# A change to a kernel

A Trainium2 kernel in Tile for eight cores. Each change is traced through the code before it is run; then its result is given, and at the end why.

## The inputs

From the reference program:

~~~python
D_MODEL = 1024
BATCH = 1
SEQ = 512
DEPTH = 2
N_MIXERS = 2
HEAD_DIM = 64
N_MIX_HEADS = 12
N_MEM_HEADS = 4
MEM_LEN = 256
D_MIX = N_MIX_HEADS * HEAD_DIM
D_MEM = N_MEM_HEADS * HEAD_DIM
D_CAT = D_MIX + D_MEM
D_FF = -(-8 * D_MODEL // (3 * 256)) * 256
N_REL_BUCKETS = 32
REL_MAX_EXACT = 16
REL_MAX_DIST = 2048
Q_BLOCK = 128
NSA_KV_HEADS = 2
NSA_GROUP = N_MIX_HEADS // NSA_KV_HEADS
CMP_LEN = 32
CMP_STRIDE = 16
CMP_HIDDEN = 256
SEL_BLOCK = 64
N_SEL = 16
WINDOW = 512
N_BRANCH = 3
FORCE_BONUS = 1e4
NSA_IN = D_MIX + 6 * NSA_KV_HEADS * HEAD_DIM + N_MIX_HEADS * N_BRANCH + D_MEM
Q_LORA = 256
KV_LORA = 128
IDX_HEADS = 8
IDX_DIM = 64
DSA_TOPK = 256
DSA_IN = Q_LORA + KV_LORA + IDX_DIM + IDX_HEADS + D_MEM
N_NSA_LAYERS = (DEPTH + 1) // 2
N_DSA_LAYERS = DEPTH // 2
NEG = -1e30
EPS = 1e-6
kernel_name = 'hybrid_nsa_dsa_memory_trunk'
~~~

The reference program's inputs, by name, type and shape, before any split over the cores:

~~~text
x: bfloat16 [1, 512, 1024]
mem: bfloat16 [1, 256, 1024]
rel_bias: bfloat16 [32, 12]
norm_mix: bfloat16 [2, 1024]
norm_ffn: bfloat16 [2, 1024]
norm_mem: bfloat16 [2, 1024]
w_mem_kv: bfloat16 [2, 1024, 512]
w_out: bfloat16 [2, 1024, 1024]
ffn_gate: bfloat16 [2, 1024, 2816]
ffn_up: bfloat16 [2, 1024, 2816]
ffn_down: bfloat16 [2, 2816, 1024]
nsa_w_in: bfloat16 [1, 1024, 1828]
nsa_gate_b: bfloat16 [1, 36]
nsa_cmp_pos_k: bfloat16 [1, 32, 64]
nsa_cmp_pos_v: bfloat16 [1, 32, 64]
nsa_cmp_k_w1: bfloat16 [1, 2048, 256]
nsa_cmp_k_b1: bfloat16 [1, 256]
nsa_cmp_k_w2: bfloat16 [1, 256, 64]
nsa_cmp_k_b2: bfloat16 [1, 64]
nsa_cmp_v_w1: bfloat16 [1, 2048, 256]
nsa_cmp_v_b1: bfloat16 [1, 256]
nsa_cmp_v_w2: bfloat16 [1, 256, 64]
nsa_cmp_v_b2: bfloat16 [1, 64]
dsa_w_in: bfloat16 [1, 1024, 712]
dsa_q_norm: bfloat16 [1, 256]
dsa_kv_norm: bfloat16 [1, 128]
dsa_w_q_up: bfloat16 [1, 256, 768]
dsa_w_uk: bfloat16 [1, 128, 12, 64]
dsa_w_uv: bfloat16 [1, 128, 12, 64]
dsa_w_q_idx: bfloat16 [1, 256, 512]
dsa_kidx_norm: bfloat16 [1, 64]
norm_final: bfloat16 [1024]
~~~

## The kernel

This version passes the check below. Parts that the changes do not touch are left out, as marked.

~~~python
import math
import ml_dtypes
import numpy as np
import concourse.bass as bass
from concourse import mybir
F32 = mybir.dt.float32
I32 = mybir.dt.int32
F32R = mybir.dt.float32r
BF = mybir.dt.bfloat16
H16 = mybir.dt.float16
AF = mybir.ActivationFunctionType
ALU = mybir.AluOpType
AX = mybir.AxisListType
NEG = -1e30
EPS = 1e-6
ALL = ("core_a", "core_b", "hbm")
GROUPS = [list(range(8))]
PITCH = 1280
def input_shard_spec():
    return {
        "w_mem_kv": (None, None, ALL),
        "ffn_gate": (None, None, ALL),
# ... lines 23 to 31 left out
def rel_bucket(n):
    if n < 16:
        return n
    v = np.float32(np.log(np.float32(n) / np.float32(16))) / np.float32(math.log(2048 / 16)) * np.float32(16)
    return min(16 + int(v), 31)
def constants():
# ... lines 38 to 47 left out
    tie = np.tile(-np.arange(512, dtype=np.float32) * np.float32(1e-30), (32, 1))
    return c.astype(ml_dtypes.bfloat16), tie
def kernel(tc, ins, outs):
# ... lines 51 to 56 left out
    scr = nc.dram_tensor("bias_scratch", [13, PITCH], BF, kind="Internal")
    import contextlib
    es = contextlib.ExitStack()
    with es:
        sb = es.enter_context(tc.sbuf_pool(name="sb", bufs=1))
        wk = es.enter_context(tc.sbuf_pool(name="wk", bufs=2))
        ps = es.enter_context(tc.psum_pool(name="ps", bufs=1))
        def S(name, shape, dt=H16, tag=None):
            return sb.tile(shape, dt, name=name, tag=tag or name)
        def W(tag, shape, dt=H16, bufs=2):
            return wk.tile(shape, dt, name=tag, tag=tag, bufs=bufs)
        def WA(nm, shape, dt=H16):
            return wk.tile(shape, dt, name=nm, tag="WA", bufs=3)
        def WB(nm, shape, dt=H16):
            return wk.tile(shape, dt, name=nm, tag="WB", bufs=3)
        def P(tag, bufs):
            return ps.tile([128, 512], F32, name="ps" + tag, tag=tag, bufs=bufs)
        def PS_():
            return P("S", 3)
        def PF():
            return P("F", 2)
        def PT():
            return P("T", 2)
        def PM():
            return P("M", 1)
        es.enter_context(tc.manual_schedule())
        pid = nc.sync.partition_id()
        def after(load, ins):
            tc.add_manual_dep(load.ins, ins.ins.name, mybir.DependencyInfo(mybir.DependencyClass.Sync, mybir.DependencyReason.DATA), reason="pace loads")
# ... lines 86 to 103 left out
        def load_norm(eng, n, nm):
            src = ins[nm].rearrange("l (k p) -> (l k) p", p=128) if n < 3 else ins[nm].rearrange("(k p) -> k p", p=128)
            eng.dma_start(out=rows[16 * n:16 * n + src.shape[0], :], in_=src)
        cst = S("cst", [128, 1056], BF)
        xo = S("xo", [64, 1024], BF)
        win = sb.tile([128, 8, 1828], BF, name="win", tag="win")
        wsrc = ins["nsa_w_in"][0].rearrange("(k p) n -> p k n", p=128)
        early = sb.tile([128, 8192], BF, name="early", tag="yrecv")
# ... lines 112 to 117 left out
        B = S("B", [128, 2, 3, 512], BF)
# ... lines 119 to 139 left out
        def loads_b():
            nc.sync.dma_start(out=scr[:, bass.ds(pid * 32, 1024)], in_=gtab[:])
            nc.sync.dma_start(out=win[:, :, 0:384], in_=wsrc[:, :, 0:384])
            nc.sync.dma_start(out=memx, in_=ins["mem"][0].rearrange("(b p) d -> p b d", p=128))
            nc.sync.dma_start(out=wmem, in_=ins["w_mem_kv"].rearrange("l (k p) n -> p l k n", p=128))
# ... lines 145 to 161 left out
        def load_wout(l):
            t = sb.tile([128, 8, 1024], BF, name="wout%d" % l, tag="wout")
            src = ins["w_out"][l].rearrange("(k p) n -> p k n", p=128)
            def piece(a):
                return lambda: nc.sync.dma_start(out=t[:, 2 * a:2 * a + 2, :], in_=src[:, 2 * a:2 * a + 2, :])
            return t, [piece(a) for a in range(4)]
        def load_ffn(l):
            g = sb.tile([128, 8, 352], BF, name="wg%d" % l, tag="wg")
            u = sb.tile([128, 8, 352], BF, name="wu%d" % l, tag="wu")
            d = sb.tile([128, 3, 1024], BF, name="wd%d" % l, tag="wd")
# ... lines 172 to 194 left out
        def load_vecs2():
            p = PM()
            pe.matmul(p[:, 0:24], lhsT=rows[32:56, :], rhs=ident[32:56, 32:56], start=True, stop=True)
            dve.tensor_copy(vecs[:, 32:56], p[:, 0:24])
            pool.tensor_tensor(scmask[:, 0], tie[32:64, 0:256], cm[32:64, :], op=ALU.add)
            pool.tensor_copy(scmask[:, 1], tie[32:64, 0:256])
            pool.tensor_tensor(scmask[:, 2], tie[32:64, 256:512], cm[32:64, :], op=ALU.add)
        def warm(n, bank=PM, src=None):
            p = bank()
            for _ in range(n):
                pe.matmul(p[:], lhsT=(src or cst)[:, 0:128], rhs=(src or cst)[:, 0:512], start=True, stop=True)
        def exchange(dst, src, **kw):
            with tc.collective(replica_groups=GROUPS, shared_outs=[dst], sems=1) as cc:
                inc = cc.remote_dma_broadcast_einops(dst, src, remote_sem=cc.sems[0], **kw)
                cc.wait_inc(cc.sems[0], inc, acquire=[dst])
# ... lines 210 to 217 left out
        def bc(ap2, n):
            return ap2.unsqueeze(2).to_broadcast([ap2.shape[0], ap2.shape[1], n])
# ... lines 220 to 237 left out
        def rsqrt_newton(y, v):
            for _ in newton_steps(y, v):
                pass
        def run(tasks, fillers=()):
            tasks = [(a, g) for a, g in tasks]
            fillers = [(a, g) for a, g in fillers]
            rnd = 0
            while tasks or fillers:
                live = [t for t in tasks if t[0] <= rnd]
                for t in live[::-1] or [None]:
                    if t and next(t[1], tasks) is tasks:
                        tasks.remove(t)
                    for f in [f for f in fillers if f[0] <= rnd]:
                        if next(f[1], fillers) is fillers:
                            fillers.remove(f)
                rnd += 1
        def rstd_of(ss_ap, n, dim, parts=128):
            t = W("rs_t", [128, 64], F32)
            dve.tensor_scalar(t[0:parts, 0:n], ss_ap, 1.0 / dim, EPS, op0=ALU.mult, op1=ALU.add)
            r = W("rs_r", [128, 64], F32)
            rsqrt_newton(r[0:parts, 0:n], t[0:parts, 0:n])
            return r
        def norm_begin(gkey, bank):
            return {"g": nidx[gkey], "sq": WA("sq", [128, 8, 64], F32R), "hg": WB("hg", [128, 8, 64], F32), "p": bank()}
        def norm_part(nm, h_sb, c0, c1):
            act.activation(nm["sq"][:, c0:c1], h_sb[:, c0:c1], AF.Square)
            pool.tensor_tensor(nm["hg"][:, c0:c1], h_sb[:, c0:c1], bc(vecs[:, nm["g"] + c0:nm["g"] + c1], 64), op=ALU.mult)
            for k in range(c0, c1):
                pe.matmul(nm["p"][:, 0:64], lhsT=ones_r[:], rhs=nm["sq"][:, k, :], start=(k == 0), stop=(k == 7))
        def norm_rstd(nm):
            r = rstd_of(nm["p"][:, 0:64], 64, 1024)
            return lambda n: r[:].unsqueeze(1).to_broadcast([128, n, 64])
        def split(src, hi, lo, scale=1.0):
            act.mul(hi, src, scale)
            if len(src.shape) == 4:
                for h in range(src.shape[1]):
                    dve.scalar_tensor_tensor(lo[:, h], in0=src[:, h], scalar=scale, in1=hi[:, h], op0=ALU.mult, op1=ALU.subtract)
            else:
                dve.scalar_tensor_tensor(lo, in0=src, scalar=scale, in1=hi, op0=ALU.mult, op1=ALU.subtract)
        def nat(every, n):
            return every[:, :, n, :].rearrange("p r (h i) -> p h r i", h=2)
        W0 = {}
# ... lines 280 to 283 left out
        def mem_stats():
            ss = W0["ss"] = W("mss", [128, 2], F32)
            junk = early[:, 7168:8192]
            for b in range(2):
                act.activation(junk, memx[:, b, :], AF.Square, accum_out=ss[:, b:b + 1])
# ... lines 289 to 367 left out
        def transpose32(Psb, n, tag="PT32"):
            pt = PT()
            for kb in range(n):
                pe.transpose(pt[:, 128 * kb:128 * kb + 128], Psb[:, 128 * kb:128 * kb + 128], idf[:])
            t = WB(tag, [128, 4, 128], F32)
            act.copy(t[:, 0:n, :], pt[:, 0:128 * n].rearrange("p (k r) -> p k r", r=128))
            return t
        def mem_attend(l, qm, OT, rk, rv):
# ... lines 376 to 385 left out
            for t in range(2):
                act.activation(Pm[:, t, :], p[:, 256 * t:256 * t + 256], AF.Exp, bias=nm[:, t:t + 1], scale=1.0, accum_out=sm[:, t:t + 1])
            rc = W("mrc", [128, 2], F32)
            dve.reciprocal(rc[:], sm[:])
            ds = []
            for t in range(2):
                d = W("diag", [128, 128], H16, bufs=4)
                dve.tensor_scalar(d[:], id16[:], rc[:, t:t + 1], None, op0=ALU.mult)
                ds.append(d)
            yield
            pt = PT()
            for t in range(2):
                for b in range(2):
                    d = ds[t]
                    pe.matmul(pt[:, 128 * (2 * t + b):128 * (2 * t + b) + 128], lhsT=Pm[:, t, 128 * b:128 * b + 128], rhs=d[:], start=True, stop=True)
            PT16 = WB("mPT", [128, 2, 2, 128], H16)
            act.copy(PT16[:], pt[:].rearrange("p (t b r) -> p t b r", t=2, b=2))
            po = PM()
            for hm in range(4):
                st = 64 * (hm % 2)
                t = hm // 2
                for b in range(2):
                    pe.matmul(po[st:st + 64, 64 * t:64 * t + 64], lhsT=rv[:, 4 + hm, 64 * b:64 * b + 64], rhs=PT16[:, t, b, st:st + 64], start=(b == 0), stop=(b == 1))
            act.copy(OT[:, 6:8, :], po[:, 0:128].rearrange("p (t i) -> p t i", t=2))
        def proj_out(OTs, hT, wout, gkey):
            p = PM()
            nm = norm_begin(gkey, PF)
            n = 8 * len(OTs)
            for ch in range(2):
                for c in range(4 * ch, 4 * ch + 4):
                    i = 0
                    for OT in OTs:
                        for k in range(8):
                            pe.matmul(p[:, 64 * c:64 * c + 64], lhsT=wout[:, k, 128 * c:128 * c + 128], rhs=OT[:, k, :], start=(i == 0), stop=(i == n - 1))
                            i += 1
                cs = slice(4 * ch, 4 * ch + 4)
                dve.tensor_tensor(hT[:, cs], hT[:, cs], p[:, 256 * ch:256 * ch + 256].rearrange("p (c i) -> p c i", c=4), op=ALU.add)
            for ch in range(2):
                norm_part(nm, hT, 4 * ch, 4 * ch + 4)
            return nm
        ffn_gates = []
        YP = ((0, 4), (4, 6), (6, 8))
        def ffn(l, hT, wts, nm):
            wg, wu, wd = wts
            np_ = 2 if l == 0 else 1
            hs = [W("hn", [128, 8, 64], H16) for _ in range(np_)]
            ev = sb.tile([128, 8192], H16, name="ev%d" % l, tag="ev")
            warm(17)
            rb = norm_rstd(nm)
            hg = nm["hg"]
            def hi(kh):
                cs = slice(4 * kh, 4 * kh + 4)
                return lambda: dve.tensor_tensor(hs[0][:, cs], hg[:, cs], rb(4), op=ALU.mult)
            def lo():
                dve.tensor_tensor(hg[:], hg[:], rb(8), op=ALU.mult)
                dve.tensor_tensor(hs[1][:], hg[:], hs[0][:], op=ALU.subtract)
            ag = dict(repeat="R p f -> S p R f")
            evp = [ev[:, 2048 * kh:2048 * kh + 2048].rearrange("p (r k i) -> p r k i", r=8, k=4) for kh in range(2)]
            parts = [(evp[kh].rearrange("p r k i -> p r (k i)"), hs[0][:, 4 * kh:4 * kh + 4].rearrange("p k i -> p (k i)"), ag, hi(kh)) for kh in range(2)]
            if l == 0:
                evl = ev[:, 4096:8192].rearrange("p (r k i) -> p r k i", r=8, k=8)
                parts.append((evl.rearrange("p r k i -> p r (k i)"), hs[1][:].rearrange("p k i -> p (k i)"), ag, lo))
            exchanges(parts)
            srcs = [[evp[0][:, :, k, :] for k in range(4)], [evp[1][:, :, k, :] for k in range(4)]]
            if l == 0:
                srcs.append([evl[:, :, k, :] for k in range(8)])
            acts = [sb.tile([128, 3, 512], H16, name="act%d_%d" % (l, i), tag="actT%d" % i) for i in range(np_)]
            ms = [128, 128, 96]
            pgs = [[PS_(), PS_()], [PS_(), PF()], [PT(), PT()]]
            for i, src in enumerate(srcs):
                for t in range(3):
                    m = ms[t]
                    for w, p in ((wg, pgs[t][0]), (wu, pgs[t][1])):
                        for kk, x in enumerate(src):
                            k = 4 * i + kk if i < 2 else kk
                            mm = pe.matmul(p[0:m, :], lhsT=w[:, k, 128 * t:128 * t + m], rhs=x, start=(i == 0 and kk == 0), stop=(i == len(srcs) - 1 and k == 7))
                            if i == len(srcs) - 1 and t == 0 and kk == 0 and w is wg:
                                ffn_gates.append(mm)
            for t in range(3):
                m = ms[t]
                pg, pu = pgs[t]
                th = WA("th", [128, 512], F32)
                act.activation(th[0:m, :], pg[0:m, :], AF.Tanh, scale=0.5)
                gs = WB("gs", [128, 512], F32)
                dve.scalar_tensor_tensor(gs[0:m, :], in0=th[0:m, :], scalar=1.0, in1=pg[0:m, :], op0=ALU.add, op1=ALU.mult)
                if np_ == 1:
                    dve.scalar_tensor_tensor(acts[0][0:m, t, :], in0=gs[0:m, :], scalar=0.5, in1=pu[0:m, :], op0=ALU.mult, op1=ALU.mult)
                else:
                    dve.scalar_tensor_tensor(gs[0:m, :], in0=gs[0:m, :], scalar=0.5, in1=pu[0:m, :], op0=ALU.mult, op1=ALU.mult)
                    act.copy(acts[0][0:m, t, :], gs[0:m, :])
                    pool.tensor_tensor(acts[1][0:m, t, :], gs[0:m, :], acts[0][0:m, t, :], op=ALU.subtract)
            ys = sb.tile([128, 4096], F32, name="ys%d" % l, tag="ev")
            yr = sb.tile([128, 4608], F32, name="yr%d" % l, tag="yrecv")
            ysend, yrecv = [], []
            so = ro = 0
            for n, (a, b) in enumerate(YP):
                f32 = l == 0 and n > 0
                nh = 2 if l == 0 and n == 0 else 1
                w = 64 * nh * (b - a) if f32 else 32 * nh * (b - a)
                nr = 9 if f32 else 8
# ... lines 486 to 530 left out
        warm(4, src=wtile)
# ... lines 532 to 538 left out
        hT = S("hT", [128, 8, 64], F32)
# ... lines 540 to 557 left out
        def rbc(n):
            return rs0[:].unsqueeze(1).to_broadcast([128, n, 64])
# ... lines 560 to 568 left out
        pack = sb.tile([128, 4096], F32, name="pack", tag="ev")
# ... lines 570 to 600 left out
        def g_q():
# ... lines 602 to 609 left out
            for e in range(2):
                st = slice(64 * e, 64 * e + 64)
                ot = slice(64 - 64 * e, 128 - 64 * e)
                act.copy(Q1[st, :, e:12:2, :], q32[st].rearrange("p j (h i) -> p h j i", h=2))
                pool.tensor_copy(Q1[ot, :, e:12:2, :], Q1[st, :, e:12:2, :])
# ... lines 615 to 619 left out
        gates = S("gates", [128, 2, 3, 3], F32)
        def g_gates():
            pr = PF()
            pe.matmul(pr[0:64, 0:1], lhsT=rs0[0:1, :], rhs=ones_f[0:1, 0:1], start=True, stop=True)
            i = 0
            for xx in (xn, xl):
                for k in range(8):
                    pe.matmul(pr[0:64, 64:100], lhsT=xx[:, k, :], rhs=win[:, k, 1536:1572], start=(i == 0), stop=(i == 15))
                    i += 1
            for t in range(2):
                proj(pr[:, 128 + 64 * t:192 + 64 * t], 1572 + 128 * t, 128)
            yield
            rc = W("rc64", [64, 1], F32)
            dve.tensor_copy(rc[:], pr[0:64, 0:1])
            yield
            dve.scalar_tensor_tensor(gl[:], in0=pr[0:64, 64:100], scalar=rc[:], in1=gb[:], op0=ALU.mult, op1=ALU.add)
            qm = W("qm32", [128, 2, 64], F32, bufs=1)
            dve.scalar_tensor_tensor(qm[:], in0=pr[:, 128:256].rearrange("p (j i) -> p j i", j=2), scalar=0.125, in1=rbc(2), op0=ALU.mult, op1=ALU.mult)
            yield
            act.activation(gl[:], gl[:], AF.Tanh, scale=0.5)
            yield
            dve.tensor_scalar(gl[:], gl[:], 0.5, 0.5, op0=ALU.mult, op1=ALU.add)
            yield
            for h in range(2):
                for hh in range(4):
                    pool.tensor_copy(gates[32 * hh:32 * hh + 32, h], gl[32 * h:32 * h + 32, :].rearrange("p (t a b) -> p t a b", t=3, a=4)[:, :, hh, :])
            for e in range(2):
                st = slice(64 * e, 64 * e + 64)
                ot = slice(64 - 64 * e, 128 - 64 * e)
                act.copy(Qm1[st, e:4:2, :], qm[st])
                yield
                dve.tensor_tensor(Qm2[st, e:4:2, :], qm[st], Qm1[st, e:4:2, :], op=ALU.subtract)
                pool.tensor_copy(Qm1[ot, e:4:2, :], Qm1[st, e:4:2, :])
                pool.tensor_copy(Qm2[ot, e:4:2, :], Qm2[st, e:4:2, :])
                yield
        Vt = [S("V%d" % br, [128, 4, 128], F32) for br in range(2)]
        cr = S("cr", [128, 8, 64], F32)
        kc = S("kc", [128, 2, 31])
        vc = S("vc", [31, 128], F32)
        PcT = sb.tile([31, 6, 128], F32, name="PcT", tag="PcT")
        o32 = S("o32", [128, 6, 64], F32)
        csum = W("csum", [128, 6], F32)
        def g_values():
            for br in range(2):
                vn = WB("vn", [128, 512], F32)
                dve.tensor_copy(vn[:].rearrange("p (h r i) -> p h r i", h=2, r=8), vr[:, :, br, :].rearrange("p r (h i) -> p h r i", h=2))
                yield
                pt = PT()
                for kb in range(4):
                    pe.transpose(pt[:, 128 * kb:128 * kb + 128], vn[:, 128 * kb:128 * kb + 128], idf[:])
                yield
                act.copy(Vt[br][:], pt[:].rearrange("p (k d) -> p k d", k=4))
                yield
        def g_compress():
            for h in range(2):
                src = kvr[:, :, 4:8, :].rearrange("p r n (g x) -> p r (n g) x", g=2)[:, :, :, 16 * h:16 * h + 16]
                (pool if h else dve).tensor_copy(rawN[:, :, h], src.rearrange("p r n x -> p n r x"))
            yield
            yield
            p = PF()
            pe.matmul(p[:, 0:48], lhsT=rows2[:], rhs=ident[0:48, 0:48], start=True, stop=True)
            yield
            dve.tensor_copy(posT[:], p[:, 0:32])
            dve.tensor_copy(vec2[:], p[:, 32:38])
            pool.tensor_copy(w2f[:], w2[:])
            cs = W("cs", [128, 64], F32)
            pool.memset(cs[:], 0.0)
            yield
            rawF = rawN.rearrange("p n h r x -> p n (h r x)")
            p = PF()
            for kv in range(2):
                o = p[32 * kv:32 * kv + 32, 0:62].rearrange("p (g n) -> p g n", g=2)
                for hl in range(2):
                    n0 = 4 * hl + 2 * kv
                    for m in range(16):
                        pe.matmul(o, lhsT=w1[:, kv, m, :], rhs=rawF[:, n0:n0 + 2, m:m + 241:8], start=(m == 0 and hl == 0), stop=(m == 15 and hl == 1))
                    yield
                for m in range(16):
                    pe.matmul(p[32 * kv:32 * kv + 32, 64:65], lhsT=w1[:, kv, m, :], rhs=posT[:, 16 * kv + m:16 * kv + m + 1], start=(m == 0), stop=(m == 15))
            cb = W("cb", [64, 1], F32)
            dve.tensor_tensor(cb[:], p[0:64, 64:65], vec2[0:64, 5:6], op=ALU.add)
            yield
            u = W("cu", [64, 62], F32)
            dve.tensor_scalar(u[:], p[0:64, 0:62], cb[:], None, op0=ALU.add)
            yield
            t1 = W("ct1", [64, 62], F32)
            dve.tensor_tensor(t1[:], u[:], u[:], op=ALU.mult)
            yield
            dve.tensor_scalar(t1[:], t1[:], 0.044715, 1.0, op0=ALU.mult, op1=ALU.add)
            yield
            dve.tensor_tensor(t1[:], t1[:], u[:], op=ALU.mult)
            yield
            t2 = W("ct2", [64, 62], F32)
            act.activation(t2[:], t1[:], AF.Tanh, scale=math.sqrt(2.0 / math.pi))
            yield
            dve.scalar_tensor_tensor(t1[:], in0=t2[:], scalar=1.0, in1=u[:], op0=ALU.add, op1=ALU.mult)
            yield
            hc = W("hc", [64, 62], F32)
            dve.tensor_scalar(hc[:], t1[:], 0.5, None, op0=ALU.mult)
            yield
            p = PF()
            pe.matmul(p[:, 0:62], lhsT=w2f[:], rhs=hc[:], start=True, stop=True)
            yield
            act.copy(cs[:, 0:62], p[:, 0:62])
            exchange(cr[:], cs[:], repeat="R p f -> S p R f")
        PARTS = {0: [(0, 0, 4)], 1: [(0, 0, 2), (1, 2, 4)], 2: [(1, 0, 4)]}
        JS = [(h, T) for h in range(2) for T in range(3)]
        def scores(s_ap, T, h, keys, bias):
            for g, a0, a1 in PARTS[T]:
                rs_ = slice(32 * a0, 32 * a1)
                for i, q in enumerate((Q1, Q2)):
                    pe.matmul(s_ap[rs_], lhsT=q[:, h, 4 * T + a0:4 * T + a1, :], rhs=keys(g), start=(i == 0), stop=False, skip_group_check=True)
            pe.matmul(s_ap, lhsT=ident, rhs=bias, start=False, stop=True, skip_group_check=True)
        def vcols(T):
            return slice(64 * PARTS[T][0][0], 64 * PARTS[T][0][0] + 64 * len(PARTS[T]))
        def g_cmp():
            kcv = W("kcv", [128, 62], F32)
            dve.tensor_reduce(kcv[:], cr[:, :, 0:62].rearrange("p r n -> p n r"), axis=AX.X, op=ALU.add)
            yield
            dve.tensor_scalar(kcv[:], kcv[:], vec2[:, 4:5], None, op0=ALU.add)
            yield
            kcf = kc[:].rearrange("p g n -> p (g n)")
            dve.tensor_copy(kcf[0:64], kcv[0:64, :])
            p = PF()
            for g in range(2):
                pe.transpose(p[0:31, 64 * g:64 * g + 64], kcv[64:128, 31 * g:31 * g + 31], idf[64:128, 64:128])
            yield
            dve.tensor_tensor(kcf[64:128], kcv[0:64, :], kcf[0:64], op=ALU.subtract)
            act.copy(vc[:], p[0:31, 0:128])
            yield
            pc = PF()
            pcv = pc[:, 0:192].rearrange("p (a n) -> p a n", a=6)
            for j, (h, T) in enumerate(JS):
                scores(pcv[:, j, 0:31], T, h, lambda g: kc[:, g, :], B[:, h, T, 31:512:16])
            yield
            cmx = W("cmx", [128, 6], F32)
            dve.tensor_reduce(cmx[:], pcv[:, :, 0:31], axis=AX.X, op=ALU.max)
            yield
            csub = W("csub", [128, 6, 31], F32, bufs=1)
            dve.tensor_tensor(csub[:], pcv[:, :, 0:31], bc(cmx[:], 31), op=ALU.subtract)
            yield
            Pc = W("Pc", [128, 6, 31], F32, bufs=1)
            act.activation(Pc[:], csub[:], AF.Exp)
            yield
            dve.tensor_reduce(csum[:], Pc[:], axis=AX.X, op=ALU.add)
            for a2 in range(2):
                pt = PF()
                for a in range(3):
                    pe.transpose(pt[0:31, 128 * a:128 * a + 128], Pc[:, 3 * a2 + a, :], idf[:])
                yield
                if a2 == 0:
                    dve.reciprocal(csum[:], csum[:])
                else:
                    dve.scalar_tensor_tensor(csum[:], in0=cmx[:], scalar=-1e29, in1=csum[:], op0=ALU.is_gt, op1=ALU.mult)
                act.copy(PcT[:, 3 * a2:3 * a2 + 3, :], pt[0:31, 0:384].rearrange("p (a r) -> p a r", a=3))
                yield
            dve.tensor_tensor(csum[:], csum[:], gates[:, :, :, 0].rearrange("p h t -> p (h t)"), op=ALU.mult)
        OTh = W("OT", [128, 8, 64])
        OTl = W("OT", [128, 8, 64])
# ... lines 779 to 781 left out
        def g_item(j):
            h, T = JS[j]
            nk = 256 * (h + 1)
            w = 64 * len(PARTS[T])
            P32s, sms, pts = [], [], []
            for br in range(2):
                s = PS_()
                def keys(g):
                    kview = kvr[:, :, 2 * br + g, :].rearrange("p r (h i) -> p h r i", h=2)
                    return kview if h == 1 else kview[:, 0]
                scores(s[:, 0:nk], T, h, keys, B[:, h, T, 0:nk])
                nm = W("nm", [128, 1], F32, bufs=4)
                dve.tensor_reduce(nm[:], s[:, 0:nk], axis=AX.X, op=ALU.max, negate=True)
                P32 = WA("P32", [128, 512], F32)
                sm = W("sm", [128, 1], F32, bufs=8)
                ex = act.activation(P32[:, 0:nk], s[:, 0:nk], AF.Exp, bias=nm[:], scale=1.0, accum_out=sm[:])
                if pending:
                    after(pending.pop(0)(), ex)
                P32s.append(P32)
                sms.append(sm)
                yield
            scs = []
            for br in range(2):
                pts.append(transpose32(P32s[br], nk // 128))
                sc = W("sc", [128, 1], F32, bufs=8)
                dve.reciprocal(sc[:], sms[br][:])
                scs.append(sc)
                yield
            po = PM()
            for br in range(2):
                dve.tensor_tensor(scs[br][:], scs[br][:], gates[:, h, T, 1 + br:2 + br], op=ALU.mult)
                for kb in range(nk // 128):
                    pe.matmul(po[:, 128 * br:128 * br + w], lhsT=pts[br][:, kb, :], rhs=Vt[br][:, kb, vcols(T)], start=(kb == 0), stop=(kb == nk // 128 - 1))
            for n, (g, a0, a1) in enumerate(PARTS[T]):
                rs_ = slice(32 * a0, 32 * a1)
                dve.tensor_scalar(o32[rs_, j, :], po[rs_, 64 * n:64 * n + 64], scs[0][rs_], None, op0=ALU.mult)
                dve.scalar_tensor_tensor(o32[rs_, j, :], in0=po[rs_, 128 + 64 * n:192 + 64 * n], scalar=scs[1][rs_], in1=o32[rs_, j, :], op0=ALU.mult, op1=ALU.add)
        def g_fin(js):
            po = PF()
            cols = {}
            c = 0
            for j in js:
                h, T = JS[j]
                w = 64 * len(PARTS[T])
                cols[j] = c
                pe.matmul(po[:, c:c + w], lhsT=PcT[:, j, :], rhs=vc[:, vcols(T)], start=True, stop=True)
                c += w
            yield
            for j in js:
                for n, (g, a0, a1) in enumerate(PARTS[JS[j][1]]):
                    rs_ = slice(32 * a0, 32 * a1)
                    c = cols[j] + 64 * n
                    dve.scalar_tensor_tensor(o32[rs_, j, :], in0=po[rs_, c:c + 64], scalar=csum[rs_, j:j + 1], in1=o32[rs_, j, :], op0=ALU.mult, op1=ALU.add)
                yield
            n = len(js)
            j0 = js[0]
            if j0:
                warm(4, PS_)
            oh = W("oh", [128, 4, 64], H16, bufs=1)
            olo = W("olo", [128, 4, 64], H16, bufs=1)
            act.copy(oh[:, 0:n], o32[:, j0:j0 + n, :])
            yield
            dve.tensor_tensor(olo[:, 0:n], o32[:, j0:j0 + n, :], oh[:, 0:n], op=ALU.subtract)
            yield
            p = PF()
            for i, o in enumerate((oh, olo)):
                for a in range(n):
                    for e in range(2):
                        pe.matmul(p[64 * e:64 * e + 64, 64 * (n * i + a):64 * (n * i + a) + 64], lhsT=o[:, a, :], rhs=id16[:].rearrange("p (a e i) -> p a e i", a=2, e=2)[:, :, e, :], start=True, stop=True)
                yield
            for j in js:
                h, T = JS[j]
                hs = slice(32 * h, 32 * h + 32)
                c = 64 * (j - j0)
                act.copy(OTh[:, 2 * T:2 * T + 2, hs], p[:, c:c + 64].rearrange("p (a i) -> p a i", a=2))
                dve.tensor_copy(OTl[:, 2 * T:2 * T + 2, hs], p[:, 64 * n + c:64 * n + c + 64].rearrange("p (a i) -> p a i", a=2))
                yield
        def g_mem0():
            while not W0.get("mem"):
                yield
            p = PS_()
            for hm in range(4):
                st = 64 * (hm % 2)
                t = hm // 2
                for i, q in enumerate((Qm1, Qm2)):
                    pe.matmul(p[st:st + 64, 256 * t:256 * t + 256], lhsT=q[:, hm, :], rhs=rk[:, hm, 0:256], start=(i == 0), stop=(i == 1))
            nm = W("mnm", [128, 2], F32)
            dve.tensor_reduce(nm[:], p[:].rearrange("p (t m) -> p t m", t=2), axis=AX.X, op=ALU.max, negate=True)
            sm = W("msm", [128, 2], F32)
            Pm = WA("P32", [128, 512], F32)
            for t in range(2):
                act.activation(Pm[:, 256 * t:256 * t + 256], p[:, 256 * t:256 * t + 256], AF.Exp, bias=nm[:, t:t + 1], scale=1.0, accum_out=sm[:, t:t + 1])
            yield
            rc = W("mrc", [128, 2], F32)
            dve.reciprocal(rc[:], sm[:])
            PTm = transpose32(Pm, 4)
            yield
            po = PM()
            for t in range(2):
                for b in range(2):
                    pe.matmul(po[:, 128 * t:128 * t + 128], lhsT=PTm[:, 2 * t + b, :], rhs=rv0[:, 4 + 2 * t:6 + 2 * t, 64 * b:64 * b + 64], start=(b == 0), stop=(b == 1))
            o = W("o32m", [128, 2, 64], F32, bufs=1)
            for t in range(2):
                for e in range(2):
                    st = slice(64 * e, 64 * e + 64)
                    dve.tensor_scalar(o[st, t, :], po[st, 128 * t + 64 * e:128 * t + 64 * e + 64], rc[st, t:t + 1], None, op0=ALU.mult)
            yield
            oh = W("omh", [128, 2, 64], H16, bufs=1)
            olo = W("oml", [128, 2, 64], H16, bufs=1)
            dve.tensor_copy(oh[:], o[:])
            dve.tensor_tensor(olo[:], o[:], oh[:], op=ALU.subtract)
            yield
            p = PF()
            for i, oo in enumerate((oh, olo)):
                for t in range(2):
                    for e in range(2):
                        pe.matmul(p[64 * e:64 * e + 64, 128 * i + 64 * t:128 * i + 64 * t + 64], lhsT=oo[:, t, :], rhs=id16[:, 64 * e:64 * e + 64], start=True, stop=True)
            yield
            act.copy(OTh[:, 6:8, :], p[:, 0:128].rearrange("p (t i) -> p t i", t=2))
            dve.tensor_copy(OTl[:, 6:8, :], p[:, 128:256].rearrange("p (t i) -> p t i", t=2))
        def g_tail():
            yield from g_compress()
            for _ in range(6):
                yield
            yield from g_cmp()
            while W0["done"] < 4:
                yield
            yield from g_fin([0, 1, 2, 3])
        W0["done"] = 0
        def g_item_(j):
            yield from g_item(j)
            W0["done"] += 1
        gq = g_q()
        for _ in range(3):
            next(gq)
        run([(0, g_mem_scale()), (0, g_mem_T())])
        gm = g_memory()
        next(gm)
        next(gm)
        run([(0, gq)])
        run([(2 * j, g_item_(j)) for j in range(6)] + [(12, g_mem0())],
            [(0, g_gates()), (0, g_values()), (0, g_tail()), (0, gm)])
        for _ in g_fin([4, 5]):
            pass
        load_vecs2()
        nmf = proj_out([OTh, OTl], hT, wout0, ("norm_ffn", 0))
        n1 = {}
        def l1_norm_part(a, b):
            if not n1:
                n1.update(norm_begin(("norm_mix", 1), PM))
            norm_part(n1, hT, a, b)
            warm(3, PF)
        yr0 = ffn(0, hT, ffn0, nmf)
        warm(4, PF)
        y_sum0(yr0, l1_norm_part)
        l1w = sb.tile([128, 9792], BF, name="l1w", tag="win")
# ... lines 938 to 951 left out
        wukT = sb.tile([64, 12, 128], H16, name="wukT", tag="PcT")
        xn1 = W("hn", [128, 8, 64], H16)
        xl1 = W("hn", [128, 8, 64], H16)
        v1 = W("rs_t", [128, 64], F32)
        dve.tensor_scalar(v1[:], n1["p"][:, 0:64], 1.0 / 1024, EPS, op0=ALU.mult, op1=ALU.add)
        y1 = W("rs_r", [128, 64], F32)
        dve.tensor_scalar(y1[:].bitcast(I32), v1[:].bitcast(I32), -0.5, float(0x5F1FFFF9), op0=ALU.mult, op1=ALU.add)
        dve.tensor_tensor(n1["hg"][:], n1["hg"][:], y1[:].unsqueeze(1).to_broadcast([128, 8, 64]), op=ALU.mult)
        l1_gate = dve.tensor_copy(xn1[:], n1["hg"][:])
        dve.tensor_tensor(xl1[:], n1["hg"][:], xn1[:], op=ALU.subtract)
        ffn1, pieces = load_ffn(1)
        for n, f in enumerate(pieces):
            d = f()
            if n == 0:
                after(d, l1_gate)
        for a in range(3):
            pt = PT()
            for b in range(4):
                hd = 4 * a + b
                pe.matmul(pt[0:64, 128 * b:128 * b + 128], lhsT=wuk[:, 64 * hd:64 * hd + 64], rhs=ident, start=True, stop=True)
            act.copy(wukT[:, 4 * a:4 * a + 4, :], pt[0:64, :].rearrange("p (b r) -> p b r", b=4))
        dve.tensor_tensor(v1[:], v1[:], y1[:], op=ALU.mult)
        dve.tensor_tensor(v1[:], v1[:], y1[:], op=ALU.mult)
# ... lines 975 to 978 left out
        warm(2)
        def proj1(p_ap, c0, c1, precise=False):
            xs = (xn1, xl1) if precise else (xn1,)
            i = 0
# ... lines 983 to 1010 left out
        for _ in ga:
# ... lines 1012 to 1018 left out
        for _ in gb_:
            pass
        ckr = S("ckr", [128, 8, 2, 64], tag="V0")
# ... lines 1022 to 1040 left out
        QI2 = S("QI2", [128, 2, 8, 32])
        p = PS_()
        for j in range(4):
            i = 0
# ... lines 1045 to 1049 left out
        rho64 = W("rc64", [64, 1], F32)
        dve.tensor_scalar(rho64[:], pw[0:64, 64:65], 8 ** -0.5 * 64 ** -0.5, None, op0=ALU.mult)
        dve.tensor_scalar(wi[:], pw[0:64, 0:8], rho64[:], None, op0=ALU.mult)
        halves = []
        for e in range(2):
            st = slice(64 * e, 64 * e + 64)
            ot = slice(64 - 64 * e, 128 - 64 * e)
            pqi = p[st, 0:256].rearrange("p (j h i) -> p h j i", j=4, h=2)
            act.copy(QI1[st, :, e:8:2, :], pqi)
            pool.tensor_copy(QI1[ot, :, e:8:2, :], QI1[st, :, e:8:2, :])
            halves.append((st, ot, pqi))
        for e, (st, ot, pqi) in enumerate(halves):
            for h in range(2):
                dve.tensor_tensor(QI2[st, h, e:8:2, :], pqi[:, h], QI1[st, h, e:8:2, :], op=ALU.subtract)
# ... lines 1064 to 1071 left out
        for h in range(2):
            for t in range(2):
                dve.tensor_scalar(wsel[:, h, t, :], rsel, wr[:, h, t:t + 1], None, op0=ALU.mult)
        OT1 = W("OT", [128, 8, 64], H16)
        ma = mem_attend(1, qm1, OT1, rk, rv1)
        warm(5)
        next(ma)
        sco = S("sco", [96, 256], F32, tag="o32")
        kview = ckr[:, :, 1, :].rearrange("p r (h i) -> p h r i", h=2)
        rls = []
        for s in range(3):
            h = 0 if s == 0 else 1
            khalf = 1 if s == 2 else 0
            rl = WA("rl", [128, 2, 256], F32)
            pl = PS_()
            for t in range(2):
                for i, q in enumerate((QI1, QI2)):
                    pe.matmul(pl[:, 256 * t:256 * t + 256], lhsT=q[:, h, 4 * t:4 * t + 4, :], rhs=kview[:, khalf], start=(i == 0), stop=(i == 1))
            act.activation(rl[:], pl[:].rearrange("p (t n) -> p t n", t=2), AF.Relu)
            rls.append((h, rl))
        next(ma)
        for s, (h, rl) in enumerate(rls):
            pr_ = PT()
            for t in range(2):
                pe.matmul(pr_[0:32, 0:256], lhsT=wsel[:, h, t, :], rhs=rl[:, t, :], start=(t == 0), stop=(t == 1))
            dve.tensor_tensor(sco[32 * s:32 * s + 32, :], pr_[0:32, 0:256], scmask[:, s], op=ALU.add)
        for _ in ma:
            pass
        q2 = W("q2", [64, 12, 64], H16, bufs=1)
        for a in range(2):
            p = PF()
            for b in range(6):
                hd = 6 * a + b
                for k in range(2):
                    pe.matmul(p[0:64, 64 * b:64 * b + 64], lhsT=wqu[:, k, 64 * hd:64 * hd + 64], rhs=cq[:, k, :], start=(k == 0), stop=(k == 1))
            act.mul(q2[:, 6 * a:6 * a + 6, :], p[0:64, 0:384].rearrange("p (b i) -> p b i", b=6), 0.125)
        qa = S("qa", [128, 2, 12, 32], tag="Q1")
        for a in range(2):
            p = PF()
            for b in range(6):
                hd = 6 * a + b
                pe.matmul(p[:, 64 * b:64 * b + 64], lhsT=wukT[:, hd, :], rhs=q2[:, hd, :], start=True, stop=True)
            act.copy(qa[:, :, 6 * a:6 * a + 6, :], p[:, 0:384].rearrange("p (b h i) -> p h b i", b=6, h=2))
        ckv = S("ckv", [128, 4, 128])
        pt = PT()
        cn = S("cn", [128, 512])
        act.copy(cn[:].rearrange("p (h r i) -> p h r i", h=2, r=8), ckr[:, :, 0, :].rearrange("p r (h i) -> p h r i", h=2))
        for kb in range(4):
            pe.matmul(pt[:, 128 * kb:128 * kb + 128], lhsT=cn[:, 128 * kb:128 * kb + 128], rhs=id16[:], start=True, stop=True)
        act.copy(ckv[:], pt[:].rearrange("p (k d) -> p k d", k=4))
        order = (3, 4, 5, 0, 1, 2)
        pre = {}
        def pre_scores(j):
            h, T = JS[j]
            s = PS_()
            nk = 256 * (h + 1)
            pe.matmul(s[:, 0:nk], lhsT=qa[:, h, 4 * T:4 * T + 4, :], rhs=cn[:, 0:nk], start=True, stop=False, skip_group_check=True)
            pe.matmul(s[:, 0:nk], lhsT=ident, rhs=B[:, h, T, 0:nk], start=False, stop=False, skip_group_check=True)
            pre[j] = s
        ol = S("ol", [128, 12, 64], tag="Q2")
        for j in order[0:3]:
            pre_scores(j)
        lst = S("lst", [96, 128], F32)
# ... lines 1135 to 1140 left out
                cur = work
        l2 = S("l2", [64, 128], F32)
        dve.tensor_copy(l2[32:64, :], lst[64:96, :])
        mg = W("mg", [64, 128], F32)
        dve.tensor_tensor(mg[32:64, 0:127], lst[32:64, 0:127], l2[32:64, 126::-1], op=ALU.min)
        dve.tensor_tensor(mg[32:64, 127:128], lst[32:64, 127:128], l2[32:64, 127:128], op=ALU.max)
        thr = S("thr", [96, 1], F32)
        dve.tensor_copy(thr[0:32, :], lst[0:32, 127:128])
        dve.tensor_reduce(thr[32:64, :], mg[32:64, :], axis=AX.X, op=ALU.max)
        dve.tensor_copy(thr[64:96, :], thr[32:64, :])
        selm = S("selm", [96, 256], BF)
        dve.tensor_scalar(selm[:], sco[:], thr[:], NEG, op0=ALU.is_lt, op1=ALU.mult)
        warm(38)
        def g_item1(j):
            h, T = JS[j]
            nk = 256 * (h + 1)
            if j not in pre:
                pre_scores(j)
            s = pre[j]
            for kh in range(h + 1):
                ks = slice(256 * kh, 256 * kh + 256)
                pe.matmul(s[:, ks], lhsT=sel[h + kh], rhs=selm[:], start=False, stop=True, skip_group_check=True)
            nm = W("nm", [128, 1], F32, bufs=4)
            dve.tensor_reduce(nm[:], s[:, 0:nk], axis=AX.X, op=ALU.max, negate=True)
            Pt = WA("Pt", [128, 512], H16)
            sm = W("sm", [128, 1], F32, bufs=8)
            act.activation(Pt[:, 0:nk], s[:, 0:nk], AF.Exp, bias=nm[:], scale=1.0, accum_out=sm[:])
            yield
            sc = W("sc", [128, 1], F32, bufs=8)
            dve.reciprocal(sc[:], sm[:])
            d = W("diag", [128, 128], H16, bufs=4)
            pool.tensor_scalar(d[:], id16[:], sc[:], None, op0=ALU.mult)
            yield
            pt = PT()
            for kb in range(nk // 128):
                pe.matmul(pt[:, 128 * kb:128 * kb + 128], lhsT=Pt[:, 128 * kb:128 * kb + 128], rhs=d[:], start=True, stop=True)
            PTt = WB("PTt", [128, 4, 128], H16)
            (act.copy if T % 2 else dve.tensor_copy)(PTt[:, 0:nk // 128, :], pt[:, 0:nk].rearrange("p (k r) -> p k r", r=128))
            yield
            po = PF()
            for kb in range(nk // 128):
                pe.matmul(po[:, 0:128], lhsT=ckv[:, kb, :], rhs=PTt[:, kb, :], start=(kb == 0), stop=(kb == nk // 128 - 1))
            act.copy(ol[:, 4 * T:4 * T + 4, 32 * h:32 * h + 32], po[:, 0:128].rearrange("p (a i) -> p a i", a=4))
        run([(n, g_item1(j)) for n, j in enumerate(order)])
        p = PF()
        for hd in range(12):
            st = 64 * (hd % 2)
            t = hd // 2
            pe.matmul(p[st:st + 64, 64 * t:64 * t + 64], lhsT=wuv[:, 64 * hd:64 * hd + 64], rhs=ol[:, hd, :], start=True, stop=True)
        dve.tensor_copy(OT1[:, 0:6, :], p[:, 0:384].rearrange("p (j i) -> p j i", j=6))
        nmf = proj_out([OT1], hT, wout1, ("norm_ffn", 1))
        fin_t = sb.tile([128, 1536], F32, name="fin_t", tag="B")
        htok = fin_t[0:64, 0:1024]
        gtok = fin_t[0:64, 1024:1536].bitcast(BF)
        nc.sync.dma_start(out=gtok, in_=ins["norm_final"].rearrange("(o n) -> o n", o=1).to_broadcast([64, 1024]))
        yr1 = ffn(1, hT, ffn1, nmf)
        for ch in range(2):
            p = PM()
            for c in range(4):
                pe.transpose(p[0:64, 128 * c:128 * c + 128], hT[:, 4 * ch + c, :], idf[:])
            act.copy(htok[:, 512 * ch:512 * ch + 512], p[0:64, :])
        ss = W("fss", [64, 4], F32)
        fin = [PT(), PT()]
        hsum = [WA("hsum", [64, 512], F32) for _ in range(2)]
        hgt = [WB("hgt", [64, 512], F32) for _ in range(2)]
        junk = WA("fjunk", [64, 512], F32)
        warm(4)
        for n, (a, b) in enumerate(YP):
            for c in range(a, b):
                for r in range(8):
                    pe.matmul(fin[c // 4][0:64, 128 * (c % 4):128 * (c % 4) + 128], lhsT=yr1[n][:, r, 0, c - a, :], rhs=id16[:], start=(r == 0), stop=(r == 7))
            ch = a // 4
            cs = slice(128 * a - 512 * ch, 128 * b - 512 * ch)
            gs = slice(128 * a, 128 * b)
            dve.tensor_tensor(hsum[ch][:, cs], fin[ch][0:64, cs], htok[:, gs], op=ALU.add)
            act.activation(junk[:, cs], hsum[ch][:, cs], AF.Square, accum_out=ss[:, n:n + 1])
            pool.tensor_tensor(hgt[ch][:, cs], hsum[ch][:, cs], gtok[:, gs], op=ALU.mult)
            if n < 2:
                warm(4)
        dve.tensor_reduce(ss[:, 3:4], ss[:, 0:3], axis=AX.X, op=ALU.add)
        r = rstd_of(ss[:, 3:4], 1, 1024, parts=64)
        os_ = [WB("os%d" % q, [64, 512], BF) if q else WA("os%d" % q, [64, 512], BF) for q in range(2)]
        orv = sb.tile([64, 2, 8, 512], BF, name="orv", tag="wout")
        def out_half(q):
            if q == 0:
                return lambda: dve.tensor_scalar(os_[0][:], hgt[0][:], r[0:64, 0:1], None, op0=ALU.mult)
            return lambda: act.activation(os_[1][:], hgt[1][:], AF.Copy, scale=r[0:64, 0:1])
        exchanges([(orv[:, q], os_[q][:], dict(repeat="R p f -> S p R f"), out_half(q)) for q in range(2)])
        for q in range(2):
            for h in range(2):
                (nc.scalar if h else nc.sync).dma_start(out=out[0, 256 * h:256 * h + 256, 512 * q:512 * q + 512].rearrange("(r i) d -> i r d", r=8), in_=orv[32 * h:32 * h + 32, q])
~~~

## The check

Each version is built for the chip and then run in the instruction-level simulator with its race detector on. The run must end, and the outputs must be finite and agree with the reference within bounds. A version can fail by a data race, a semaphore race, a deadlock, NaN or inf, wrong values, a read of memory that it has not written, or a refusal by the build. The simulator fills memory that was never written with NaN and refuses most reads of bytes that still belong to an earlier tile. Tile gives a tile its slot at its first write; tiles of one tag take their slots in the order in which the code first writes them, while other ready work may be reordered; a deadlock over slots is found when the kernel is built.

## Change 1, to the kernel above

~~~diff
--- before.py
+++ after.py
@@ -430,7 +430,7 @@
             np_ = 2 if l == 0 else 1
             hs = [W("hn", [128, 8, 64], H16) for _ in range(np_)]
             ev = sb.tile([128, 8192], H16, name="ev%d" % l, tag="ev")
-            warm(17)
+            warm(17 - 3 * l)
             rb = norm_rstd(nm)
             hg = nm["hg"]
             def hi(kh):
@@ -658,6 +658,7 @@
         vc = S("vc", [31, 128], F32)
         PcT = sb.tile([31, 6, 128], F32, name="PcT", tag="PcT")
         o32 = S("o32", [128, 6, 64], F32)
+        oc32 = S("oc32", [128, 6, 64], F32)
         csum = W("csum", [128, 6], F32)
         def g_values():
             for br in range(2):
@@ -812,31 +813,42 @@
                 dve.tensor_tensor(scs[br][:], scs[br][:], gates[:, h, T, 1 + br:2 + br], op=ALU.mult)
                 for kb in range(nk // 128):
                     pe.matmul(po[:, 128 * br:128 * br + w], lhsT=pts[br][:, kb, :], rhs=Vt[br][:, kb, vcols(T)], start=(kb == 0), stop=(kb == nk // 128 - 1))
+            if not W0["oc"]:
+                W0["late"].append(j)
             for n, (g, a0, a1) in enumerate(PARTS[T]):
                 rs_ = slice(32 * a0, 32 * a1)
-                dve.tensor_scalar(o32[rs_, j, :], po[rs_, 64 * n:64 * n + 64], scs[0][rs_], None, op0=ALU.mult)
+                if W0["oc"]:
+                    dve.scalar_tensor_tensor(o32[rs_, j, :], in0=po[rs_, 64 * n:64 * n + 64], scalar=scs[0][rs_], in1=oc32[rs_, j, :], op0=ALU.mult, op1=ALU.add)
+                else:
+                    dve.tensor_scalar(o32[rs_, j, :], po[rs_, 64 * n:64 * n + 64], scs[0][rs_], None, op0=ALU.mult)
                 dve.scalar_tensor_tensor(o32[rs_, j, :], in0=po[rs_, 128 + 64 * n:192 + 64 * n], scalar=scs[1][rs_], in1=o32[rs_, j, :], op0=ALU.mult, op1=ALU.add)
-        def g_fin(js):
+        def g_cmpout():
             po = PF()
             cols = {}
             c = 0
-            for j in js:
-                h, T = JS[j]
+            for j, (h, T) in enumerate(JS):
                 w = 64 * len(PARTS[T])
                 cols[j] = c
                 pe.matmul(po[:, c:c + w], lhsT=PcT[:, j, :], rhs=vc[:, vcols(T)], start=True, stop=True)
                 c += w
             yield
-            for j in js:
+            for j in range(6):
                 for n, (g, a0, a1) in enumerate(PARTS[JS[j][1]]):
                     rs_ = slice(32 * a0, 32 * a1)
                     c = cols[j] + 64 * n
-                    dve.scalar_tensor_tensor(o32[rs_, j, :], in0=po[rs_, c:c + 64], scalar=csum[rs_, j:j + 1], in1=o32[rs_, j, :], op0=ALU.mult, op1=ALU.add)
-                yield
+                    if j % 2:
+                        act.activation(oc32[rs_, j, :], po[rs_, c:c + 64], AF.Copy, scale=csum[rs_, j:j + 1])
+                    else:
+                        dve.tensor_scalar(oc32[rs_, j, :], po[rs_, c:c + 64], csum[rs_, j:j + 1], None, op0=ALU.mult)
+                if j % 2:
+                    yield
+        def g_emit(js):
             n = len(js)
             j0 = js[0]
-            if j0:
-                warm(4, PS_)
+            late = [j for j in js if j in W0["late"]]
+            if late:
+                ls = slice(late[0], late[-1] + 1)
+                dve.tensor_tensor(o32[:, ls], o32[:, ls], oc32[:, ls], op=ALU.add)
             oh = W("oh", [128, 4, 64], H16, bufs=1)
             olo = W("olo", [128, 4, 64], H16, bufs=1)
             act.copy(oh[:, 0:n], o32[:, j0:j0 + n, :])
@@ -848,7 +860,7 @@
                 for a in range(n):
                     for e in range(2):
                         pe.matmul(p[64 * e:64 * e + 64, 64 * (n * i + a):64 * (n * i + a) + 64], lhsT=o[:, a, :], rhs=id16[:].rearrange("p (a e i) -> p a e i", a=2, e=2)[:, :, e, :], start=True, stop=True)
-                yield
+            yield
             for j in js:
                 h, T = JS[j]
                 hs = slice(32 * h, 32 * h + 32)
@@ -901,12 +913,21 @@
             dve.tensor_copy(OTl[:, 6:8, :], p[:, 128:256].rearrange("p (t i) -> p t i", t=2))
         def g_tail():
             yield from g_compress()
-            for _ in range(6):
+            for _ in range(7):
                 yield
             yield from g_cmp()
-            while W0["done"] < 4:
-                yield
-            yield from g_fin([0, 1, 2, 3])
+            yield from g_cmpout()
+            W0["oc"] = True
+            emitted = 0
+            while emitted < 6:
+                if W0["done"] > emitted:
+                    js = list(range(emitted, min(W0["done"], emitted + 4)))
+                    emitted = js[-1] + 1
+                    yield from g_emit(js)
+                else:
+                    yield
+        W0["oc"] = False
+        W0["late"] = []
         W0["done"] = 0
         def g_item_(j):
             yield from g_item(j)
@@ -919,10 +940,9 @@
         next(gm)
         next(gm)
         run([(0, gq)])
+        gt = g_tail()
         run([(2 * j, g_item_(j)) for j in range(6)] + [(12, g_mem0())],
-            [(0, g_gates()), (0, g_values()), (0, g_tail()), (0, gm)])
-        for _ in g_fin([4, 5]):
-            pass
+            [(0, gt), (0, g_gates()), (0, g_values()), (0, gt), (0, gm)])
         load_vecs2()
         nmf = proj_out([OTh, OTl], hT, wout0, ("norm_ffn", 0))
         n1 = {}
@@ -1089,12 +1109,12 @@
                     pe.matmul(pl[:, 256 * t:256 * t + 256], lhsT=q[:, h, 4 * t:4 * t + 4, :], rhs=kview[:, khalf], start=(i == 0), stop=(i == 1))
             act.activation(rl[:], pl[:].rearrange("p (t n) -> p t n", t=2), AF.Relu)
             rls.append((h, rl))
-        next(ma)
         for s, (h, rl) in enumerate(rls):
             pr_ = PT()
             for t in range(2):
                 pe.matmul(pr_[0:32, 0:256], lhsT=wsel[:, h, t, :], rhs=rl[:, t, :], start=(t == 0), stop=(t == 1))
             dve.tensor_tensor(sco[32 * s:32 * s + 32, :], pr_[0:32, 0:256], scmask[:, s], op=ALU.add)
+        next(ma)
         for _ in ma:
             pass
         q2 = W("q2", [64, 12, 64], H16, bufs=1)
@@ -1112,13 +1132,14 @@
                 hd = 6 * a + b
                 pe.matmul(p[:, 64 * b:64 * b + 64], lhsT=wukT[:, hd, :], rhs=q2[:, hd, :], start=True, stop=True)
             act.copy(qa[:, :, 6 * a:6 * a + 6, :], p[:, 0:384].rearrange("p (b h i) -> p h b i", b=6, h=2))
-        ckv = S("ckv", [128, 4, 128])
+        cnkv = S("cnkv", [128, 1024], tag="oc32")
+        cn = cnkv[:, 0:512]
+        ckv = cnkv[:, 512:1024].rearrange("p (k d) -> p k d", k=4)
         pt = PT()
-        cn = S("cn", [128, 512])
-        act.copy(cn[:].rearrange("p (h r i) -> p h r i", h=2, r=8), ckr[:, :, 0, :].rearrange("p r (h i) -> p h r i", h=2))
+        act.copy(cn.rearrange("p (h r i) -> p h r i", h=2, r=8), ckr[:, :, 0, :].rearrange("p r (h i) -> p h r i", h=2))
         for kb in range(4):
             pe.matmul(pt[:, 128 * kb:128 * kb + 128], lhsT=cn[:, 128 * kb:128 * kb + 128], rhs=id16[:], start=True, stop=True)
-        act.copy(ckv[:], pt[:].rearrange("p (k d) -> p k d", k=4))
+        act.copy(ckv, pt[:].rearrange("p (k d) -> p k d", k=4))
         order = (3, 4, 5, 0, 1, 2)
         pre = {}
         def pre_scores(j):
@@ -1150,7 +1171,11 @@
         dve.tensor_copy(thr[64:96, :], thr[32:64, :])
         selm = S("selm", [96, 256], BF)
         dve.tensor_scalar(selm[:], sco[:], thr[:], NEG, op0=ALU.is_lt, op1=ALU.mult)
-        warm(38)
+        warm(36)
+        def g_warm1():
+            for _ in range(14):
+                warm(1)
+                yield
         def g_item1(j):
             h, T = JS[j]
             nk = 256 * (h + 1)
@@ -1181,7 +1206,7 @@
             for kb in range(nk // 128):
                 pe.matmul(po[:, 0:128], lhsT=ckv[:, kb, :], rhs=PTt[:, kb, :], start=(kb == 0), stop=(kb == nk // 128 - 1))
             act.copy(ol[:, 4 * T:4 * T + 4, 32 * h:32 * h + 32], po[:, 0:128].rearrange("p (a i) -> p a i", a=4))
-        run([(n, g_item1(j)) for n, j in enumerate(order)])
+        run([(n // 2, g_item1(j)) for n, j in enumerate(order)], [(0, g_warm1())])
         p = PF()
         for hd in range(12):
             st = 64 * (hd % 2)
@@ -1193,18 +1218,17 @@
         htok = fin_t[0:64, 0:1024]
         gtok = fin_t[0:64, 1024:1536].bitcast(BF)
         nc.sync.dma_start(out=gtok, in_=ins["norm_final"].rearrange("(o n) -> o n", o=1).to_broadcast([64, 1024]))
-        yr1 = ffn(1, hT, ffn1, nmf)
         for ch in range(2):
-            p = PM()
+            p = PT()
             for c in range(4):
                 pe.transpose(p[0:64, 128 * c:128 * c + 128], hT[:, 4 * ch + c, :], idf[:])
             act.copy(htok[:, 512 * ch:512 * ch + 512], p[0:64, :])
+        yr1 = ffn(1, hT, ffn1, nmf)
         ss = W("fss", [64, 4], F32)
         fin = [PT(), PT()]
         hsum = [WA("hsum", [64, 512], F32) for _ in range(2)]
         hgt = [WB("hgt", [64, 512], F32) for _ in range(2)]
         junk = WA("fjunk", [64, 512], F32)
-        warm(4)
         for n, (a, b) in enumerate(YP):
             for c in range(a, b):
                 for r in range(8):
@@ -1215,8 +1239,6 @@
             dve.tensor_tensor(hsum[ch][:, cs], fin[ch][0:64, cs], htok[:, gs], op=ALU.add)
             act.activation(junk[:, cs], hsum[ch][:, cs], AF.Square, accum_out=ss[:, n:n + 1])
             pool.tensor_tensor(hgt[ch][:, cs], hsum[ch][:, cs], gtok[:, gs], op=ALU.mult)
-            if n < 2:
-                warm(4)
         dve.tensor_reduce(ss[:, 3:4], ss[:, 0:3], axis=AX.X, op=ALU.add)
         r = rstd_of(ss[:, 3:4], 1, 1024, parts=64)
         os_ = [WB("os%d" % q, [64, 512], BF) if q else WA("os%d" % q, [64, 512], BF) for q in range(2)]
~~~

### Trace

**Step 1. The diff, hunk by hunk.**
- `warm(17 - 3 * l)`: 17 dummy matmuls for l=0, 14 for l=1, tag M.
- `oc32 = S("oc32", [128, 6, 64], F32)`: a new SBUF tag.
- `g_item`: reads `W0["oc"]`, and either adds onto `oc32` or records j in `W0["late"]`.
- `g_fin` splits into `g_cmpout` (one F bank, all six j, into `oc32`) and `g_emit` (late add, fp16 split, transpose to `OTh`/`OTl`).
- `g_tail`: seven idle yields, then `g_cmp`, `g_cmpout`, and an emit loop.
- The filler list holds `gt` twice, and first.
- `next(ma)` moves below the `sco` loop.
- `cn` and `ckv` become views of `cnkv`, tag `oc32`.
- `warm(36)`, `g_warm1`, and starts `n // 2`.
- The `htok` transposes move before `ffn(1)`, in tag T; three closing warms go.

**Step 2. Can one generator stand twice in `fillers`?** `run` iterates over a copy and calls `fillers.remove(f)` on exhaustion, which removes the first equal tuple. If `gt` ends at its first place, the second place also gets the default and removes the other entry. If it ends at the second place, one entry goes then and one next round. The calls are never nested. Closed.

**Step 3. Are `gates` and `Vt` written before `g_item` reads them?** Item 0 reads them on its fifth call, in round 4, after items 2 and 1. Passes before it: 1+1+2+2+2 = 8. `g_gates` writes `gates` on call 6, and `g_values` writes `Vt[1]` on call 6. Both precede. `gt` reads `gates` only on call 37, pass 19. Closed by that count.

**Step 4. Tag F, two slots, with `gt` stepped twice per pass.**
- Pass 1: `g_gates` takes F1.
- Pass 2: call 3 takes F2, and call 4 reads it last (`posT`, `vec2`).
- Pass 3: call 5 takes F3, and `g_gates` then reads F1 last in `qm`.
- Call 10 reads F3 last (`u`); call 17 takes F4, and call 18 copies it.
- Call 27 takes F5, read at 28; call 29 takes F6, last read at 31; 33 and 35 take F7 and F8, each read on the next call; 37 takes the `g_cmpout` bank, read through call 40.

The emit bank and the one in `g_mem0` make two. A second emit takes its bank only after the first emit's last copies. `g_memory` is left out, so any F bank of its own is not judged. The printed tiles fit.

**Step 5. The bank in `g_cmpout`.** Widths are 64, 128, 64, twice: 512 fp32, exactly 2 KiB. Each matmul is a lone start/stop group on its own columns, so clearing the bits of the bank loses no sum: the Trainium skill's PSUM page says that bits are cleared, not data. Operands are `PcT[:, j, :]` (31 rows) and `vc` (31 rows). ScalarE and VectorE both read the bank; Tile orders the two engines on one bank, as the collision rule demands. `AF.Copy` with a per-partition scale is within what an ACTIVATE takes.

**Step 6. Is `oc32` complete before it is read?** For T=0 and T=2 one part covers partitions 0–127; for T=1 two parts cover 0–63 and 64–127. All six j are written by call 40, and `W0["oc"] = True` follows on call 41. An item finishing earlier takes the plain `tensor_scalar` and enters `late`; there is no yield between the append and the branch. Emission starts only after the flag.

Items finish in index order, so `late` is a prefix and `slice(late[0], late[-1] + 1)` has no gap. An item finishing later adds `oc32` itself. Each j therefore gets the compressed branch once. Closed.

**Step 7. `g_emit` sizes.** `min(W0["done"], emitted + 4)` bounds n by 4, the width of `oh` and `olo`. The bank needs 64·2·4 = 512 columns. For n=1, columns are 0–63 and 64–127, and the reads at `c` and `64 * n + c` agree. The loop ends at 6, so every `OTh` column of T 0–2 is written before `proj_out`. `g_mem0` writes 6:8. The writes finish.

**Step 8. Does `gt` read inputs too early?** `w1`, `rows2` and `w2` are now read some passes sooner. Their loads, and what `pending` holds, are left out; this cannot be decided from the printed lines.

**Step 9. `cnkv` in the slot of `oc32`.** 1024 fp16 are 2048 B, and `oc32` needs 1536 B, so the tag takes 2048 B in place of two 1024 B tags: no growth. `oc32` has its last read in the emits, before layer 1. `cn` columns are written before the matmuls read them, and `ckv` is the other half. The views are sliced as access patterns. Closed.

**Step 10. The moved `next(ma)`.** The `rl` tiles fill the three WA slots; the `sco` loop now reads them before the next stage is traced, which only eases WA. The first stage's bank, partly left out, lives longer, but no S or M bank is allocated in between. Closed on the printed lines.

**Step 11. `n // 2`: can slots lock?** Write p0..p5 for places in `order`. First WA writes come as p1, p0 (round 0), p3, p2 (round 1), p5, p4 (round 2). WA has three slots, so p2's Exp waits for the Pt matmul of p1, traced in round 2. Its inputs (`d` from Pool, `sc` from VectorE) do not need p2's Exp. p4's S bank can take p3's, freed by an Exp that has its slot.

p4's Exp waits for a third release, p3's Pt matmul, which needs a T bank: p1's `act.copy`, or p0's VectorE copy. The `act.copy` is traced behind p4's Exp, and p0's PTt follows p1's in tag WB. A strict ScalarE order would close a cycle there. But that copy is itself ready once p1's matmul is done, and other ready work may pass an instruction lacking its slot. It then frees T, p3's matmul runs, and WA frees. What `manual_schedule` forbids is not printed, so this place stays the open risk.

**Step 12. Remaining places.** `g_warm1` writes an M bank that nobody reads, and no item uses M. The `htok` transposes read `hT` after `proj_out`; their T banks are copied out before the `ffn(1)` banks are written. Removing the final warms takes no wait with it. `W0["oc"]` and `late` are set before the generators run.

**Step 13. Weighing.** No certain fault is found. The riskiest new data access is the `oc32` read in `g_item`, closed by `W0["oc"] = True` after `g_cmpout`. The remaining doubt is a slot deadlock from `n // 2`, which depends on whether the ready `act.copy` may go ahead. The forecast is a pass, with deadlock the first alternative.

Verdict before the run: it passes the check (chance of passing: 69 in 100).

### Result

The version deadlocked.

~~~text
concourse.bass_interp.DeadlockException: Deadlock detected!
Tile Pt_2331 (needed by I-2333, InstActivation from kernel.py::1192) is waiting for a slot of tag 'WA' of pool 'wk' (bufs=3); all of that tag's slots are held by Pt_2288, Pt_2297, Pt_2320.
Tile psT_2378 (needed by I-2379, InstMatmult from kernel.py::1201) is waiting for a slot of tag 'T' of pool 'ps' (bufs=2); all of that tag's slots are held by psT_2348, psT_2357.
If the tiles on a line above must be live at the same time, raise bufs= for their tag or give some of them another tag.
Core 0, ins I-2354, InstTensorCopy from kernel.py::1203 deadlocked waiting for instruction I-2333, InstActivation from kernel.py::1192 to start in instruction I-2354
Core 0, ins I-2363, InstTensorCopy from kernel.py::1203 deadlocked waiting for instruction I-2354, InstTensorCopy from kernel.py::1203 to start in instruction I-2363
Core 0, ins I-2367, InstReciprocal from kernel.py::1195 deadlocked waiting for instruction I-2363, InstTensorCopy from kernel.py::1203 to start in instruction I-2367
Core 0, ins I-2369, InstTensorScalarPtr from kernel.py::1197 deadlocked waiting for instruction I-2367, InstReciprocal from kernel.py::1195 to complete in instruction I-2369
Core 0, ins I-2373, InstReciprocal from kernel.py::1195 deadlocked waiting for instruction I-2333, InstActivation from kernel.py::1192 to complete in instruction I-2373
Core 0, ins I-2373, InstReciprocal from kernel.py::1195 deadlocked waiting for instruction I-2367, InstReciprocal from kernel.py::1195 to start in instruction I-2373
Core 0, ins I-2375, InstTensorScalarPtr from kernel.py::1197 deadlocked waiting for instruction I-2373, InstReciprocal from kernel.py::1195 to complete in instruction I-2375
Core 0, ins I-2375, InstTensorScalarPtr from kernel.py::1197 deadlocked waiting for instruction I-2369, InstTensorScalarPtr from kernel.py::1197 to start in instruction I-2375
[cut]
~~~

## Trying a fix

Step 11 found this cycle: `act.copy` I-2354 waits behind Exp I-2333; WB order holds I-2363 to I-2354, keeping T from psT_2378; its matmul I-2379 must free WA for Pt_2331. Moving item 4's copy to VectorE breaks it and keeps `n // 2`. The message is cut.

~~~diff
--- before.py
+++ after.py
@@ -1201,5 +1201,5 @@
                 pe.matmul(pt[:, 128 * kb:128 * kb + 128], lhsT=Pt[:, 128 * kb:128 * kb + 128], rhs=d[:], start=True, stop=True)
             PTt = WB("PTt", [128, 4, 128], H16)
-            (act.copy if T % 2 else dve.tensor_copy)(PTt[:, 0:nk // 128, :], pt[:, 0:nk].rearrange("p (k r) -> p k r", r=128))
+            (act.copy if j == 1 else dve.tensor_copy)(PTt[:, 0:nk // 128, :], pt[:, 0:nk].rearrange("p (k r) -> p k r", r=128))
             yield
             po = PF()
~~~

On VectorE item 4's copy precedes both reciprocals of round 3, so T frees, item 0's matmul runs and WA opens for I-2333. In round 3 item 5's copy waits for a WB slot that item 4's last matmul frees without needing that copy. Item 1's ScalarE copy likewise waits only for item 0's last matmul. No space is added. A fault hidden behind the deadlock, such as a race or wrong values, is the remaining risk, so a pass is likely. Chance of passing: 84 in 100.

The patched version passed the check.

The run confirms that moving this one copy to VectorE breaks the ring; it tested no other start spacing, and the patched version was not run on a chip. The patch cures the fault for the check and keeps `n // 2`; it gives up ScalarE's share of one copy, leaving VectorE five of the six. In the forecast, "waits only for item 0's last matmul" is false: item 1's copy also needs its own matmuls, and item 2's `PTt` is written first.

## Why change 1 failed

The deciding rule comes from the message and the code: under `tc.manual_schedule()` an instruction without its slot holds later ones of its engine, and first writes in a tag keep the written order. Before the change one item started per round, so at most three `Pt` tiles were needed at once, and the matmuls that release a fourth item's slot were written a round before its Exp.

On a chip. The build stops while the instructions are being ordered, so no program exists and nothing reaches a chip.

The trace in hindsight. Step 11 wrote out nearly the whole ring, then dismissed it with "other ready work may pass an instruction lacking its slot", taken from the general statement about reordering.

The printed `es.enter_context(tc.manual_schedule())` covers this code. Step 11 named it, yet let the weaker reading decide. The run that deadlocked shows the copy held behind the Exp, and the patched version passed once that copy alone had left ScalarE.

A count would also have warned: six WA first writes precede the earliest third stage, p1's, and four of those tiles are still unreleased at p3's, against three slots, while the old starts needed only three. Step 13 then ranked the pass above a deadlock that Step 11 had almost wholly written out.

Step 9 holds a smaller error: `oc32` does not have its last read in the emits. Call 41 of `gt` falls in pass 21, in round 9, so items 3 to 5, whose fifth calls come in rounds 10, 12 and 14, read it in `g_item`. These reads too come before layer 1, so the reuse of the slot stands.

To carry over. When start rounds in a software pipeline under `tc.manual_schedule()` are changed, count the tiles of each tag first written before the oldest one's release is written. If they exceed `bufs`, follow the release through the engine queues and other tags in written order, and do not assume that a ready copy passes a stalled instruction.
